# A change to a kernel

A Trainium2 kernel in Tile. Each change is traced through the code before it is run; then its result is given, and at the end why.

## The inputs

From the reference program:

~~~python
D_MODEL = 1024
BATCH = 1
SEQ = 1024
DEPTH = 2
MIX_WIDTH = D_MODEL
A_HEADS = 4
A_HEAD_DIM = MIX_WIDTH // 2 // A_HEADS
A_WIDTH = A_HEADS * A_HEAD_DIM
B_HEADS = 4
B_HEAD_DIM = MIX_WIDTH // 2 // B_HEADS
B_WIDTH = B_HEADS * B_HEAD_DIM
IN_AB = A_WIDTH + 2 * B_WIDTH
CONV_WIDTH = 31
POOL_WINDOWS = (2, 4, 8, 16)
C_GROUPS = len(POOL_WINDOWS)
C_GROUP_DIM = D_MODEL // C_GROUPS
D_FF = int(math.ceil((8 * D_MODEL / 3) / 256) * 256)
N_EVEN = (DEPTH + 1) // 2
N_ODD = DEPTH // 2
RMS_EPS = 1e-6
LN_EPS = 1e-5
kernel_name = "hybrid_fnet_conformer_poolformer_encoder"
_drawn_inputs = setup_inputs
def setup_inputs(seed: int = 0) -> dict:
    key = jax.random.key(seed)
    ks = jax.random.split(key, 20)
    f32 = jnp.float32
    nrm = lambda k, shape, fan_in: jax.random.normal(k, shape, f32) * (fan_in ** -0.5)
    gain = lambda k, shape: 1.0 + 0.05 * jax.random.normal(k, shape, f32)
    return {
        "x": jax.random.normal(ks[0], (BATCH, SEQ, D_MODEL), f32),
        "norm_mix_g": gain(ks[1], (DEPTH, D_MODEL)),
        "norm_ffn_g": gain(ks[2], (DEPTH, D_MODEL)),
        "w_in_ab": nrm(ks[3], (N_EVEN, D_MODEL, IN_AB), D_MODEL),
        "fnet_map": nrm(ks[4], (N_EVEN, A_HEADS, A_HEAD_DIM, A_HEAD_DIM), A_HEAD_DIM),
        "conv_w": nrm(ks[5], (N_EVEN, CONV_WIDTH, B_WIDTH), CONV_WIDTH),
        "conv_b": 0.02 * jax.random.normal(ks[6], (N_EVEN, B_WIDTH), f32),
        "conv_ln_g": gain(ks[7], (N_EVEN, B_WIDTH)),
        "conv_ln_b": 0.02 * jax.random.normal(ks[8], (N_EVEN, B_WIDTH), f32),
        "w_out_ab": nrm(ks[9], (N_EVEN, MIX_WIDTH, D_MODEL), MIX_WIDTH),
        "pool_map": nrm(ks[10], (N_ODD, C_GROUPS, C_GROUP_DIM, C_GROUP_DIM), C_GROUP_DIM),
        "pool_scale": 1.0 + 0.1 * jax.random.normal(ks[11], (N_ODD, D_MODEL), f32),
        "ffn_w_gate": nrm(ks[12], (DEPTH, D_MODEL, D_FF), D_MODEL),
        "ffn_w_up": nrm(ks[13], (DEPTH, D_MODEL, D_FF), D_MODEL),
        "ffn_w_down": nrm(ks[14], (DEPTH, D_FF, D_MODEL), D_FF),
        "final_g": gain(ks[15], (D_MODEL,)),
    }
def setup_inputs(seed=0):
    import zlib
    import numpy as np
    out = dict(_drawn_inputs(seed))
    spreads = {}
    factors = {'conv_b': 3.744, 'conv_ln_b': 7.314}
    for name, (base, spread) in spreads.items():
        noise = np.random.default_rng([zlib.crc32(name.encode()), seed]).standard_normal(out[name].shape)
        drawn = base * np.exp(spread * noise) if base else spread * noise
        out[name] = __import__('jax').numpy.asarray(drawn.astype(out[name].dtype))
    for name, factor in factors.items():
        out[name] = (out[name] * factor).astype(out[name].dtype)
    return out
~~~

## The kernel

This version passes the check below.

~~~python
import math
from contextlib import ExitStack
import numpy as np
import concourse.bass as bass
import concourse.tile as tile
from concourse import mybir
from concourse._compat import with_exitstack
F32 = mybir.dt.float32
F32R = mybir.dt.float32r
AF = mybir.ActivationFunctionType
ALU = mybir.AluOpType
PSUM = bass.MemoryType.PSUM
P = 128
S = 1024
D = 1024
KD = D // P
FF = 2816
NF = FF // P
TH = 512
TAPS = 31
PAD = TAPS // 2
UW = S + 2 * PAD
GROUPS = [4, 4, 4, 4, 4, 2]
WINDOWS = (2, 4, 8, 16)
RMS_EPS = 1e-6
LN_EPS = 1e-5
HALVES = (slice(0, TH), slice(TH, S))
V_MIX, V_FFN, V_FIN, V_CB, V_LG, V_LB, V_PS = 0, 16, 32, 40, 44, 48, 52
NV = 60
@with_exitstack
def trunk(ctx: ExitStack, tc: tile.TileContext, xT, vecs, cw, w_in, w_out, fmap, pmap,
          wg, wu, wd, cen_m, dft_h, dft_l, seq_h, seq_l, out):
    nc = tc.nc
    const = ctx.enter_context(tc.tile_pool(name="const", bufs=1))
    psum = ctx.enter_context(tc.tile_pool(name="psum", bufs=1, space=PSUM))
    arena = ctx.enter_context(tc.tile_pool(name="arena", bufs=1))
    def big(name, dt=F32, shape=(P, 1024)):
        return arena.tile(list(shape), dt, tag="big", name=name, bufs=30)
    def wide(name, cols=UW, dt=F32):
        return arena.tile([P, cols], dt, tag="wide", name=name, bufs=4)
    def half(name, dt=F32):
        return arena.tile([P, TH], dt, tag="half", name=name, bufs=14)
    def bank():
        return psum.tile([P, TH], F32, tag="ps", name="ps", bufs=6)
    TT = nc.vector.tensor_tensor
    STT = nc.vector.scalar_tensor_tensor
    vec = const.tile([P, NV], F32, name="vec")
    nc.scalar.dma_start(vec, vecs)
    cwt = const.tile([P, 4, TAPS], F32, name="cwt")
    nc.scalar.dma_start(cwt, cw)
    ones = const.tile([P, P], F32, name="ones")
    nc.vector.memset(ones, 1.0 / P)
    onesd = const.tile([P, P], F32, name="onesd")
    nc.vector.memset(onesd, 1.0 / D)
    cen = const.tile([P, P], F32, name="cen")
    nc.scalar.dma_start(cen, cen_m)
    eps = const.tile([P, 2], F32, name="eps")
    nc.vector.memset(eps[:, 0:1], RMS_EPS)
    nc.vector.memset(eps[:, 1:2], LN_EPS)
    gneg = const.tile([P, NV], F32, name="gneg")
    nc.vector.tensor_scalar(out=gneg, in0=vec, scalar1=-0.5, scalar2=None, op0=ALU.mult)
    def split(hi, lo, src, eng=None):
        nc.scalar.copy(hi, src)
        (eng or nc.vector).tensor_tensor(out=lo, in0=src, in1=hi.bitcast(F32), op=ALU.subtract)
    def mm3(ps, lhs, rhs, start, stop):
        (lh, ll), (rh, rl) = lhs, rhs
        nc.tensor.matmul(ps, lh, rh, start=start, stop=False)
        nc.tensor.matmul(ps, lh, rl, start=False, stop=False)
        nc.tensor.matmul(ps, ll, rh, start=False, stop=stop)
    def load_w(src, cols=1024, eng=None):
        raw = arena.tile([P, 1024], F32, tag="raw", name="raw", bufs=3)
        nc.sync.dma_start(raw[:, :cols], src)
        wh = arena.tile([P, 1024], F32R, tag="w", name="wh", bufs=6)
        wl = arena.tile([P, 1024], F32R, tag="w", name="wl", bufs=6)
        split(wh[:, :cols], wl[:, :cols], raw[:, :cols], eng)
        return wh, wl
    def wslice(w, i):
        return w[0][:, i * P:(i + 1) * P], w[1][:, i * P:(i + 1) * P]
    def rsqrt2(ps, e):
        y, v = half("y"), half("v")
        nc.scalar.activation(y, ps, AF.Abs_reciprocal_sqrt, bias=eps[:, e:e + 1])
        STT(out=v, in0=ps, scalar=(RMS_EPS, LN_EPS)[e], in1=y, op0=ALU.add, op1=ALU.mult)
        TT(out=v, in0=v, in1=y, op=ALU.mult)
        STT(out=v, in0=v, scalar=-3.0, in1=y, op0=ALU.add, op1=ALU.mult)
        return v
    def sq_acc(acc, src, first):
        if first:
            nc.scalar.activation(acc, src, AF.Square)
        else:
            sq = half("sq")
            nc.scalar.activation(sq, src, AF.Square)
            TT(out=acc, in0=acc, in1=sq, op=ALU.add)
    def inv_from(acc):
        ps = bank()
        nc.tensor.matmul(ps, onesd, acc, start=True, stop=True)
        return rsqrt2(ps, 0)
    def inv_rms(xs, t):
        acc = half("acc")
        for k in range(KD):
            sq_acc(acc, xs[k][:, HALVES[t]], k == 0)
        return inv_from(acc)
    gx_h = [big(f"gxh{k}", F32R) for k in range(KD)]
    gx_l = [big(f"gxl{k}", F32R) for k in range(KD)]
    def load_x(t):
        hs = HALVES[t]
        acc = half("acc")
        for k in range(KD):
            xin = half("xin")
            nc.sync.dma_start(xin, xT[k][:, hs])
            g = gneg[:, V_MIX + k:V_MIX + k + 1]
            nc.scalar.activation(gx_h[k][:, hs], xin, AF.Copy, scale=g)
            STT(out=gx_l[k][:, hs], in0=xin, scalar=g, in1=gx_h[k][:, hs].bitcast(F32),
                op0=ALU.mult, op1=ALU.subtract)
            sq_acc(acc, xin, k == 0)
        return inv_from(acc)
    def in_w(m):
        return load_w(w_in[m])
    def in_mm(w, t):
        ps = bank()
        for k in range(KD):
            mm3(ps, wslice(w, k), (gx_h[k][:, HALVES[t]], gx_l[k][:, HALVES[t]]), k == 0, k == KD - 1)
        return ps
    invs = [None, None]
    us = [wide(f"u{c}") for c in range(4)]
    for u in us:
        nc.gpsimd.memset(u[:, 0:PAD], 0.0)
        nc.gpsimd.memset(u[:, PAD + S:UW], 0.0)
    def vg(c, t, wv, wgt):
        pv, pg = in_mm(wv, t), in_mm(wgt, t)
        vt, g = half("vt"), half("g")
        TT(out=vt, in0=pv, in1=invs[t], op=ALU.mult)
        TT(out=g, in0=pg, in1=invs[t], op=ALU.mult)
        nc.scalar.activation(g, g, AF.Sigmoid)
        TT(out=us[c][:, PAD + t * TH:PAD + (t + 1) * TH], in0=vt, in1=g, op=ALU.mult)
    wv = in_w(4)
    invs[0] = load_x(0)
    wgt = in_w(8)
    vg(0, 0, wv, wgt)
    invs[1] = load_x(1)
    vg(0, 1, wv, wgt)
    for c in range(1, 4):
        w1 = in_w(4 + c), in_w(8 + c)
        for t in range(2):
            vg(c, t, *w1)
    df_hl = half("df_hl", F32R)
    df_h, df_l = df_hl[:, 0:2 * P], df_hl[:, 2 * P:4 * P]
    nc.gpsimd.dma_start(df_h, dft_h)
    nc.gpsimd.dma_start(df_l, dft_l)
    fm_h, fm_l = load_w(fmap, 512)
    tb_h = [big(f"tbh{i}", F32R, (P, 2, 4, P)) for i in range(2)]
    tb_l = [big(f"tbl{i}", F32R, (P, 2, 4, P)) for i in range(2)]
    for i in range(2):
        ps = bank()
        mm3(ps, (df_h[:, i * P:(i + 1) * P], df_l[:, i * P:(i + 1) * P]),
            (fm_h[:, :512], fm_l[:, :512]), True, True)
        psv = ps.rearrange("p (h e) -> p h e", h=4)
        for hh in range(2):
            pv = psv[:, 2 * hh:2 * hh + 2, :]
            nc.scalar.copy(tb_h[hh][:, :, i, :], pv)
            TT(out=tb_l[hh][:, :, i, :], in0=pv, in1=tb_h[hh][:, :, i, :].bitcast(F32), op=ALU.subtract)
    for dst in tb_h + tb_l:
        nc.vector.tensor_scalar(out=dst[:, :, 2:4, :], in0=dst[:, :, 0:2, :].bitcast(F32),
                                scalar1=-1.0, scalar2=None, op0=ALU.mult)
    sq_h, sq_l = [None] * 4, [None] * 4
    def load_seq(c):
        sq_h[c], sq_l[c] = big(f"sqh{c}", F32R), big(f"sql{c}", F32R)
        nc.gpsimd.dma_start(sq_h[c], seq_h[c])
        nc.gpsimd.dma_start(sq_l[c], seq_l[c])
    load_seq(0)
    load_seq(1)
    z_h, z_l = [], []
    for h in range(4):
        w = in_w(h)
        at = big("at")
        for t in range(2):
            TT(out=at[:, HALVES[t]], in0=in_mm(w, t), in1=invs[t], op=ALU.mult)
        zs = half("zs")
        z_h.append(big("zh", F32R))
        z_l.append(big("zl", F32R))
        q = [at[:, a * 256:(a + 1) * 256] for a in range(4)]
        z0, z1 = zs[:, 0:256], zs[:, 256:512]
        TT(out=z0, in0=q[0], in1=q[2], op=ALU.add)
        TT(out=z1, in0=q[1], in1=q[3], op=ALU.add)
        TT(out=q[0], in0=q[0], in1=q[2], op=ALU.subtract)
        TT(out=q[1], in0=q[1], in1=q[3], op=ALU.subtract)
        TT(out=q[2], in0=z0, in1=z1, op=ALU.add)
        TT(out=q[3], in0=z0, in1=z1, op=ALU.subtract)
        split(z_h[h], z_l[h], at)
    load_seq(2)
    load_seq(3)
    PLAN = ([(2, 1)], [(0, 1), (1, 2)], [(3, 1)], [(0, 1), (1, 0)])
    yb_h = [big(f"ybh{k}", F32R) for k in range(4)] + [None] * 4
    yb_l = [big(f"ybl{k}", F32R) for k in range(4)] + [None] * 4
    for cp in range(2):
        for h in range(4):
            yv_h = yb_h[h].rearrange("p (d c) -> p c d", c=4)
            yv_l = yb_l[h].rearrange("p (d c) -> p c d", c=4)
            wcs = []
            for c in (2 * cp, 2 * cp + 1):
                ps = bank()
                psv = ps.rearrange("p (j n) -> p j n", j=2)
                for j in range(2):
                    n = len(PLAN[c])
                    for i, (zi, tb) in enumerate(PLAN[c]):
                        o = zi * 256 + j * P
                        rhs = tuple(tt[h // 2][:, h % 2, tb:tb + 2, :].rearrange("p a e -> p (a e)")
                                    for tt in (tb_h, tb_l))
                        mm3(psv[:, j, :], (z_h[h][:, o:o + P], z_l[h][:, o:o + P]), rhs, i == 0, i == n - 1)
                wh, wl = half("wch", F32R), half("wcl", F32R)
                nc.scalar.copy(wh, ps)
                TT(out=wl, in0=ps, in1=wh.bitcast(F32), op=ALU.subtract)
                wcs.append((wh, wl))
            ps = bank()
            psv = ps.rearrange("p (c n) -> p c n", c=2)
            for ci, (wh, wl) in enumerate(wcs):
                c = 2 * cp + ci
                n = 0
                for j in range(2):
                    for r in range(2):
                        o = (j * 2 + r) * P
                        g = (r * 2 + j) * 256
                        mm3(psv[:, ci, :], (wh[:, o:o + P], wl[:, o:o + P]),
                            (sq_h[c][:, g:g + 256], sq_l[c][:, g:g + 256]), n == 0, n == 3)
                        n += 1
            nc.scalar.copy(yv_h[:, 2 * cp:2 * cp + 2, :], psv)
            TT(out=yv_l[:, 2 * cp:2 * cp + 2, :], in0=psv,
               in1=yv_h[:, 2 * cp:2 * cp + 2, :].bitcast(F32), op=ALU.subtract)
    xs = [big(f"x{k}") for k in range(KD)]
    for k in range(KD):
        nc.sync.dma_start(xs[k], xT[k])
    def op_one(hf, w, m, t):
        ks = range(4 * hf, 4 * hf + 4)
        ps = bank()
        for k in ks:
            mm3(ps, wslice(w, (k % 4) * 2 + m % 2),
                (yb_h[k][:, HALVES[t]], yb_l[k][:, HALVES[t]]), k == ks[0], k == ks[-1])
        TT(out=xs[m][:, HALVES[t]], in0=ps, in1=xs[m][:, HALVES[t]], op=ALU.add)
    for mp in range(4):
        w = load_w(w_out[mp])
        for m in (2 * mp, 2 * mp + 1):
            for t in range(2):
                op_one(0, w, m, t)
    def conv_dve(c):
        acc = psum.tile([P, S], F32, tag="acc", name="acc", bufs=1)
        cv = []
        for i in range(TAPS - 1):
            wv = cwt[:, c, i:i + 1]
            src = us[c][:, i:i + S]
            if i == 0:
                nc.vector.tensor_scalar(out=acc, in0=src, scalar1=wv,
                                        scalar2=vec[:, V_CB + c:V_CB + c + 1],
                                        op0=ALU.mult, op1=ALU.add)
            else:
                STT(out=acc, in0=src, scalar=wv, in1=acc, op0=ALU.mult, op1=ALU.add)
        for t in range(2):
            cv.append(half("cv"))
            o = TAPS - 1 + t * TH
            STT(out=cv[t], in0=us[c][:, o:o + TH], scalar=cwt[:, c, TAPS - 1:TAPS],
                in1=acc[:, HALVES[t]], op0=ALU.mult, op1=ALU.add)
        return cv
    def conv_pool(c):
        cv = []
        for t in range(2):
            a = half("cv")
            cv.append(a)
            for i in range(TAPS):
                wv = cwt[:, c, i:i + 1]
                src = us[c][:, i + t * TH:i + (t + 1) * TH]
                if i == 0:
                    nc.scalar.activation(a, src, AF.Identity, scale=wv, bias=vec[:, V_CB + c:V_CB + c + 1])
                else:
                    pr = arena.tile([P, TH], F32, tag="pr", name="pr", bufs=2)
                    nc.scalar.activation(pr, src, AF.Copy, scale=wv)
                    nc.gpsimd.tensor_tensor(out=a, in0=a, in1=pr, op=ALU.add)
        return cv
    def conv_ln(c, cv):
        yb_h[4 + c], yb_l[4 + c] = big(f"ybh{4 + c}", F32R), big(f"ybl{4 + c}", F32R)
        for t in range(2):
            hs = HALVES[t]
            ps = bank()
            nc.tensor.matmul(ps, cen, cv[t], start=True, stop=True)
            sq = half("sq")
            nc.scalar.activation(sq, ps, AF.Square)
            ps2 = bank()
            nc.tensor.matmul(ps2, ones, sq, start=True, stop=True)
            rs = rsqrt2(ps2, 1)
            TT(out=rs, in0=ps, in1=rs, op=ALU.mult)
            sv = half("sv")
            nc.scalar.activation(sv, rs, AF.Silu, bias=vec[:, V_LB + c:V_LB + c + 1],
                                 scale=gneg[:, V_LG + c:V_LG + c + 1])
            split(yb_h[4 + c][:, hs], yb_l[4 + c][:, hs], sv)
    cvs = [conv_pool(0)] + [None] * 3
    for c in range(1, 4):
        cvs[c] = conv_dve(c)
        conv_ln(c, cvs[c])
        if c == 1:
            conv_ln(0, cvs[0])
    for t in range(2):
        for mp in range(4):
            w = load_w(w_out[4 + mp])
            for m in (2 * mp, 2 * mp + 1):
                op_one(1, w, m, t)
    def ffn(layer):
        h_h = [big(f"hh{k}", F32R) for k in range(KD)]
        h_l = [big(f"hl{k}", F32R) for k in range(KD)]
        gcol = V_FFN + 8 * layer
        for t in range(2):
            inv = inv_rms(xs, t)
            for k in range(KD):
                hf = half("hf")
                STT(out=hf, in0=xs[k][:, HALVES[t]], scalar=gneg[:, gcol + k:gcol + k + 1],
                    in1=inv, op0=ALU.mult, op1=ALU.mult)
                split(h_h[k][:, HALVES[t]], h_l[k][:, HALVES[t]], hf)
        acts = {}
        def gate_up(f):
            g_w = load_w(wg[layer, f])
            u_w = load_w(wu[layer, f])
            alloc = wide if f % 4 == 0 else big
            a_h, a_l = alloc("ah", dt=F32R), alloc("al", dt=F32R)
            acts[f] = (a_h, a_l)
            for t in range(2):
                hs = HALVES[t]
                pg, pu = bank(), bank()
                for ps, w in ((pg, g_w), (pu, u_w)):
                    for k in range(KD):
                        mm3(ps, wslice(w, k), (h_h[k][:, hs], h_l[k][:, hs]), k == 0, k == KD - 1)
                s = half("s")
                nc.scalar.activation(s, pg, AF.Silu)
                TT(out=s, in0=pu, in1=s, op=ALU.mult)
                split(a_h[:, hs], a_l[:, hs], s)
        offs = [sum(GROUPS[:i]) for i in range(len(GROUPS))]
        def down(gi):
            gk = GROUPS[gi]
            base = offs[gi] * P * D
            def wload(mp):
                n = P * gk * 256
                src = wd[layer, base + mp * n:base + (mp + 1) * n].rearrange("(p q) -> p q", p=P)
                return load_w(src, gk * 256)
            def one(w, m, t):
                hs = HALVES[t]
                ps = bank()
                for i in range(gk):
                    a_h, a_l = acts[offs[gi] + i]
                    mm3(ps, wslice(w, i * 2 + m % 2), (a_h[:, hs], a_l[:, hs]), i == 0, i == gk - 1)
                TT(out=xs[m][:, hs], in0=ps, in1=xs[m][:, hs], op=ALU.add)
            if gi == len(GROUPS) - 1:
                for t in range(2):
                    for mp in range(4):
                        w = wload(mp)
                        for m in (2 * mp, 2 * mp + 1):
                            one(w, m, t)
            else:
                for mp in range(4):
                    w = wload(mp)
                    for m in (2 * mp, 2 * mp + 1):
                        for t in range(2):
                            one(w, m, t)
        ends = {offs[i] + GROUPS[i] - 1: i for i in range(len(GROUPS))}
        for f in range(NF):
            gate_up(f)
            if f - 1 in ends:
                down(ends[f - 1])
        down(len(GROUPS) - 1)
    ffn(0)
    invs = [inv_rms(xs, t) for t in range(2)]
    M = 8
    HW = S + 2 * M
    for g, w in enumerate(WINDOWS):
        pw = load_w(pmap[g], 512)
        pairs = []
        for kk in range(2):
            k = 2 * g + kk
            hp = wide("hp", HW)
            nc.gpsimd.memset(hp[:, 0:M], 0.0)
            nc.gpsimd.memset(hp[:, M + S:HW], 0.0)
            for t in range(2):
                STT(out=hp[:, M + t * TH:M + (t + 1) * TH], in0=xs[k][:, HALVES[t]],
                    scalar=gneg[:, V_MIX + 8 + k:V_MIX + 8 + k + 1], in1=invs[t],
                    op0=ALU.mult, op1=ALU.mult)
            cur, width, step = hp, HW, 1
            while step < w:
                nxt = wide("pw", HW)
                width -= step
                TT(out=nxt[:, 0:width], in0=cur[:, 0:width], in1=cur[:, step:step + width], op=ALU.add)
                cur, step = nxt, 2 * step
            off = M - w // 2
            d = big("pd")
            hv = hp[:, M:M + S]
            STT(out=d, in0=cur[:, off:off + S], scalar=1.0 / w, in1=hv, op0=ALU.mult, op1=ALU.subtract)
            for pos in list(range(w // 2)) + list(range(S - w // 2 + 1, S)):
                cnt = min(pos + w // 2, S) - max(pos - w // 2, 0)
                STT(out=d[:, pos:pos + 1], in0=cur[:, off + pos:off + pos + 1], scalar=1.0 / cnt,
                    in1=hv[:, pos:pos + 1], op0=ALU.mult, op1=ALU.subtract)
            dh, dl = big("dh", F32R), big("dl", F32R)
            split(dh, dl, d)
            pairs.append((dh, dl))
        for mi in range(2):
            m = 2 * g + mi
            for t in range(2):
                hs = HALVES[t]
                ps = bank()
                for kk in range(2):
                    mm3(ps, wslice(pw, kk * 2 + mi), (pairs[kk][0][:, hs], pairs[kk][1][:, hs]),
                        kk == 0, kk == 1)
                STT(out=xs[m][:, hs], in0=ps, scalar=vec[:, V_PS + m:V_PS + m + 1], in1=xs[m][:, hs],
                    op0=ALU.mult, op1=ALU.add)
    ffn(1)
    for t in range(2):
        hs = HALVES[t]
        inv = inv_rms(xs, t)
        for k in range(KD):
            o = half("o")
            STT(out=o, in0=xs[k][:, hs], scalar=gneg[:, V_FIN + k:V_FIN + k + 1], in1=inv,
                op0=ALU.mult, op1=ALU.mult)
            nc.sync.dma_start(out[k][:, hs], o)
def _round_f32r(a):
    b = np.ascontiguousarray(a, np.float32).view(np.uint32).astype(np.uint64)
    b = (b + 0x7FF + ((b >> 12) & 1)) & 0xFFFFF000
    return b.astype(np.uint32).view(np.float32)
def _pair(a):
    hi = _round_f32r(a.astype(np.float32))
    return hi, (a.astype(np.float32) - hi).astype(np.float32)
def _tables():
    i = np.arange(P)
    ang = 2.0 * np.pi * np.outer(i, i) / P
    norm = 1.0 / math.sqrt(S * P)
    dft = np.concatenate([np.sin(ang), np.cos(ang)], 1)
    b = np.arange(256)
    d = np.arange(256)
    blocks = []
    for c in range(4):
        th = 2.0 * np.pi * ((np.outer(b, 4 * d + c)) % S) / S
        for fn in (np.cos, np.sin):
            m = fn(th) * norm
            for j in range(2):
                blocks.append(m[j * P:(j + 1) * P])
    seq = np.concatenate(blocks, 1).reshape(P, 4, 1024).transpose(1, 0, 2)
    return _pair(dft) + _pair(seq)
def _cols(v):
    return np.ascontiguousarray(v.reshape(-1, P).T)
def kernel(**inputs):
    import concourse.bacc as _bacc
    from concourse.bass_utils import run_bass_kernel_spmd as _run
    f = {k: np.ascontiguousarray(v) for k, v in inputs.items()}
    a = {}
    a["xT"] = np.ascontiguousarray(f["x"][0].T).reshape(KD, P, S)
    a["vecs"] = np.concatenate(
        [_cols(f["norm_mix_g"]), _cols(f["norm_ffn_g"]), _cols(f["final_g"]), _cols(f["conv_b"]),
         _cols(f["conv_ln_g"]), _cols(f["conv_ln_b"]), _cols(f["pool_scale"])], 1)
    a["cw"] = np.ascontiguousarray(f["conv_w"][0].reshape(TAPS, 4, P).transpose(2, 1, 0))
    def tiles(w, mw):
        k, m = w.shape
        return np.ascontiguousarray(
            w.reshape(k // P, P, m // mw, mw).transpose(2, 1, 0, 3)).reshape(m // mw, P, k // P * mw)
    a["w_in"] = tiles(f["w_in_ab"][0], P)
    wo = f["w_out_ab"][0]
    a["w_out"] = np.concatenate([tiles(wo[:512], 256), tiles(wo[512:], 256)], 0)
    a["fmap"] = np.ascontiguousarray(f["fnet_map"][0].transpose(1, 0, 2)).reshape(P, 512)
    a["pmap"] = np.stack([tiles(f["pool_map"][0, g], 256)[0] for g in range(4)])
    a["wg"] = np.stack([tiles(f["ffn_w_gate"][l], P) for l in range(2)])
    a["wu"] = np.stack([tiles(f["ffn_w_up"][l], P) for l in range(2)])
    wd = []
    for l in range(2):
        parts, o = [], 0
        for g in GROUPS:
            parts.append(tiles(f["ffn_w_down"][l, o * P:(o + g) * P], 256).reshape(-1))
            o += g
        wd.append(np.concatenate(parts))
    a["wd"] = np.stack(wd)
    a["cen"] = (np.eye(P) - 1.0 / P).astype(np.float32)
    a["dft_h"], a["dft_l"], a["seq_h"], a["seq_l"] = _tables()
    nc = _bacc.Bacc("TRN2", target_bir_lowering=False, num_devices=1)
    arrays, args = {}, []
    for name, v in a.items():
        v = np.ascontiguousarray(v)
        arrays[f"in_{name}"] = v
        args.append(nc.dram_tensor(f"in_{name}", v.shape, mybir.dt.from_np(v.dtype), kind="ExternalInput").ap())
    args.append(nc.dram_tensor("out_0", (KD, P, S), F32, kind="ExternalOutput").ap())
    with tile.TileContext(nc) as tc:
        trunk(tc, *args)
    r = _run(nc, [arrays], core_ids=[0])
    got = np.asarray(r.results[0]["out_0"]).reshape(D, S)
    return np.ascontiguousarray(got.T).reshape(1, S, D)
~~~

## The check

Each version is built for the chip and then run in the instruction-level simulator with its race detector on. The run must end, and the outputs must be finite and agree with the reference within bounds. A version can fail by a data race, a semaphore race, a deadlock, NaN or inf, wrong values, a read of memory that it has not written, or a refusal by the build. The simulator fills memory that was never written with NaN and refuses most reads of bytes that still belong to an earlier tile. Tile gives a tile its slot at its first write; tiles of one tag take their slots in the order in which the code first writes them, while other ready work may be reordered; a deadlock over slots is found when the kernel is built. The race detector takes semaphore waits and drains, with what follows from them, as order. Queue order serves between TensorE's matmuls and transposes, except in the row-tile case below; on another engine it does not order a compute instruction's write after an earlier compute instruction's read, whatever the distance. It also counts as data races, when nothing orders them, two engines on one PSUM bank and 32-partition quadrant, reads included; two matmuls from different row tiles of one tiling mode into one bank and quadrant; and two Pool instructions in which different Q7 cores both read or both write the same 16 partitions, the cores being counted from each operand's start partition. A wait on an engine's compute instruction covers its earlier compute instructions. Most reads of SBUF or PSUM bytes last written under another tensor's name are refused, padding included.

## Change 1, to the kernel above

~~~diff
--- before.py
+++ after.py
@@ -45,15 +45,15 @@
     TT = nc.vector.tensor_tensor
     STT = nc.vector.scalar_tensor_tensor
     vec = const.tile([P, NV], F32, name="vec")
-    nc.scalar.dma_start(vec, vecs)
+    nc.gpsimd.dma_start(vec, vecs)
     cwt = const.tile([P, 4, TAPS], F32, name="cwt")
-    nc.scalar.dma_start(cwt, cw)
+    nc.gpsimd.dma_start(cwt, cw)
     ones = const.tile([P, P], F32, name="ones")
     nc.vector.memset(ones, 1.0 / P)
     onesd = const.tile([P, P], F32, name="onesd")
     nc.vector.memset(onesd, 1.0 / D)
     cen = const.tile([P, P], F32, name="cen")
-    nc.scalar.dma_start(cen, cen_m)
+    nc.gpsimd.dma_start(cen, cen_m)
     eps = const.tile([P, 2], F32, name="eps")
     nc.vector.memset(eps[:, 0:1], RMS_EPS)
     nc.vector.memset(eps[:, 1:2], LN_EPS)
@@ -67,9 +67,9 @@
         nc.tensor.matmul(ps, lh, rh, start=start, stop=False)
         nc.tensor.matmul(ps, lh, rl, start=False, stop=False)
         nc.tensor.matmul(ps, ll, rh, start=False, stop=stop)
-    def load_w(src, cols=1024, eng=None):
+    def load_w(src, cols=1024, eng=None, q=nc.sync):
         raw = arena.tile([P, 1024], F32, tag="raw", name="raw", bufs=3)
-        nc.sync.dma_start(raw[:, :cols], src)
+        q.dma_start(raw[:, :cols], src)
         wh = arena.tile([P, 1024], F32R, tag="w", name="wh", bufs=6)
         wl = arena.tile([P, 1024], F32R, tag="w", name="wl", bufs=6)
         split(wh[:, :cols], wl[:, :cols], raw[:, :cols], eng)
@@ -101,20 +101,26 @@
         return inv_from(acc)
     gx_h = [big(f"gxh{k}", F32R) for k in range(KD)]
     gx_l = [big(f"gxl{k}", F32R) for k in range(KD)]
-    def load_x(t):
+    def load_x(t, eng):
+        xin = []
+        for k in range(KD):
+            xin.append(half("xin"))
+            eng.dma_start(xin[k], xT[k][:, HALVES[t]])
+        return xin
+    def split_x(t, xin):
         hs = HALVES[t]
+        for k in range(KD):
+            g = gneg[:, V_MIX + k:V_MIX + k + 1]
+            nc.scalar.activation(gx_h[k][:, hs], xin[k], AF.Copy, scale=g)
+            STT(out=gx_l[k][:, hs], in0=xin[k], scalar=g, in1=gx_h[k][:, hs].bitcast(F32),
+                op0=ALU.mult, op1=ALU.subtract)
+    def acc_x(xin):
         acc = half("acc")
         for k in range(KD):
-            xin = half("xin")
-            nc.sync.dma_start(xin, xT[k][:, hs])
-            g = gneg[:, V_MIX + k:V_MIX + k + 1]
-            nc.scalar.activation(gx_h[k][:, hs], xin, AF.Copy, scale=g)
-            STT(out=gx_l[k][:, hs], in0=xin, scalar=g, in1=gx_h[k][:, hs].bitcast(F32),
-                op0=ALU.mult, op1=ALU.subtract)
-            sq_acc(acc, xin, k == 0)
-        return inv_from(acc)
-    def in_w(m):
-        return load_w(w_in[m])
+            sq_acc(acc, xin[k], k == 0)
+        return acc
+    def in_w(m, q=nc.sync):
+        return load_w(w_in[m], q=q)
     def in_mm(w, t):
         ps = bank()
         for k in range(KD):
@@ -126,18 +132,29 @@
         nc.gpsimd.memset(u[:, 0:PAD], 0.0)
         nc.gpsimd.memset(u[:, PAD + S:UW], 0.0)
     def vg(c, t, wv, wgt):
-        pv, pg = in_mm(wv, t), in_mm(wgt, t)
+        vg_evac(c, t, in_mm(wv, t), in_mm(wgt, t))
+    def vg_evac(c, t, pv, pg):
         vt, g = half("vt"), half("g")
         TT(out=vt, in0=pv, in1=invs[t], op=ALU.mult)
         TT(out=g, in0=pg, in1=invs[t], op=ALU.mult)
         nc.scalar.activation(g, g, AF.Sigmoid)
         TT(out=us[c][:, PAD + t * TH:PAD + (t + 1) * TH], in0=vt, in1=g, op=ALU.mult)
-    wv = in_w(4)
-    invs[0] = load_x(0)
-    wgt = in_w(8)
-    vg(0, 0, wv, wgt)
-    invs[1] = load_x(1)
-    vg(0, 1, wv, wgt)
+    xin0 = load_x(0, nc.sync)
+    wv = in_w(4, nc.scalar)
+    split_x(0, xin0)
+    pv = [in_mm(wv, 0)]
+    wgt = in_w(8, nc.scalar)
+    xin1 = load_x(1, nc.sync)
+    pg = [in_mm(wgt, 0)]
+    acc = acc_x(xin0)
+    split_x(1, xin1)
+    pv.append(in_mm(wv, 1))
+    invs[0] = inv_from(acc)
+    acc = acc_x(xin1)
+    pg.append(in_mm(wgt, 1))
+    invs[1] = inv_from(acc)
+    for t in range(2):
+        vg_evac(0, t, pv[t], pg[t])
     for c in range(1, 4):
         w1 = in_w(4 + c), in_w(8 + c)
         for t in range(2):
~~~

### Trace

1. Diff, hunk by hunk.
 - `vec`, `cwt` and `cen` loads move from the scalar queue to `nc.gpsimd.dma_start`. SBUF tiles of the `const` pool, shapes unchanged.
 - `load_w` gains `q=nc.sync`, the queue that loads `raw` (tag `raw`, 3 slots). Tag `w` (6 slots) is unchanged.
 - `load_x` becomes three functions: `load_x(t, eng)` (eight DMAs into eight `half("xin")` tiles), `split_x` (writes `gx_h`, `gx_l`), `acc_x` (`half("acc")`, plus `half("sq")` inside `sq_acc`). `in_w` passes `q`.
 - `vg` is cut into the matmuls and `vg_evac`. The start-up sequence for c = 0 is reordered. Tags touched: `half` (14 slots), `ps` (6 banks), `raw`, `w`.

2. Queues of the constant loads. `nc.gpsimd.dma_start(vec, vecs)` is F32 to F32, DRAM to SBUF. The Trainium skill's DMA page ties only transpose, accumulate and cast to one kind of queue, so this plain load is legal on GpSimd. First reader: `nc.vector.tensor_scalar(out=gneg, in0=vec, ...)`. The write and read name the same tile, so Tile puts a wait between the DMA and the reader whichever queue issued it. `cwt` is first read in `conv_pool(0)` and `cen` in `conv_ln`, each under its own name. This closes.

3. `load_w(..., q=nc.sync)`. Is the default bound at a point where `nc` exists? `nc = tc.nc` is the first line of `trunk`, and the `def` comes after it. `load_w(fmap, 512)` still uses sync. `in_w(4, nc.scalar)` issues an HWDGE load on the scalar queue, then `split` reads `raw[:, :cols]` under the same tile. Slots: `wv` takes raw 1 and w 1-2, `wgt` takes raw 2 and w 3-4. The c = 1 weights then take w 5-6 and, for the second pair, need w 1-2, released by `in_mm(wv, 1)`, which is earlier in the code and does not depend on them. This closes.

4. PSUM banks under the new order. The `ps` tiles are first written in the order: pv0, pg0, pv1, the bank of `inv_from(acc)` for t = 0, pg1, the bank of `inv_from(acc)` for t = 1. That is 6 tiles against `bufs=6`. With `acc` in `conv_dve` at two banks the total is 8 banks, as before. pv0 and pg0 are held until `vg_evac(0, 0, ...)`. The seventh bank request, from `vg(1, 0, ...)`, comes after both `vg_evac` calls in the code and can take a bank that `rsqrt2` or `vg_evac` has released. No cycle arises among the banks.

5. Values. `split_x` does the same activation and STT as before on the same halves of `gx_h[k]`. `in_mm(wv, 0)` reads `gx_h[k][:, HALVES[0]]`, written by `split_x(0, xin0)` just above. `in_mm(wv, 1)` follows `split_x(1, xin1)`. `vg_evac` reads `invs[t]`, both assigned before its loop. The arithmetic is unchanged if the sequence runs.

6. Tag `half`, 14 slots. Does the new lifetime of the `xin` tiles fit? No `half` tile is written before this block: `df_hl` comes later, and `rsqrt2` and `sq_acc` are only called from here on. First writes in code order:
 - `load_x(0, nc.sync)`: xin0[0] to xin0[7] take slots 1 to 8.
 - `in_w`, `split_x(0, xin0)`, `in_mm(wv, 0)`: no `half` tile.
 - `load_x(1, nc.sync)`: xin1[0] to xin1[5] take slots 9 to 14. xin1[6] is the fifteenth tile and xin1[7] the sixteenth.
 - `acc = acc_x(xin0)`: `half("acc")` is the seventeenth, and `sq` tiles follow.

7. What frees a slot for xin1[6]? The earliest candidate is xin0[0]. Its accessors are the DMA, the `AF.Copy` activation and the STT of `split_x(0, xin0)`, and then `sq_acc(acc, xin[k], k == 0)` of `acc_x(xin0)`. A tile's release depends on all its accessors, so after `split_x` alone xin0[0] is still held. For k = 0 the last reader is `nc.scalar.activation(acc, src, AF.Square)`, whose output is the new `acc` tile of the same tag.

8. Can that Square run while xin1[6] is waiting? Its output is the first write of `acc`, so it must get a `half` slot. In tag order `acc` comes after xin1[6] and xin1[7]. So xin1[6] waits for the release of xin0[0]; that release waits for the Square; the Square waits for a slot for `acc`; and `acc` is behind xin1[6]. Middle trip k = 3: xin0[3] is released by a Square into an `sq` tile, further behind still. Last trip k = 7: the same.

9. Could one of xin1[0..5] free a slot instead? Their last reader is `acc_x(xin1)`, which comes after `inv_from(acc)` of t = 0 and writes its own new `acc` tile. That is later still. So none of the 14 held tiles can be released without a new `half` tile.

10. Does reordering of other ready work help? `split_x`, the matmuls and the weight loads may go ahead, but they take or free no `half` slot. The order of first writes inside the tag is fixed, and the loads have no input dependence, so the six xin1 DMAs are placed and fill the pool. In the earlier code each `xin` was read by its Square in the same trip, after `acc` had been placed at k = 0, so at most a few were held at once. The new order raises the need to 16 xin plus `acc` plus `sq`, which is 18 against 14. The cycle holds on every schedule.

11. Weighing. Queue moves, banks, `raw`, `w` and values close in steps 2 to 5. The cycle over `half` slots in steps 6 to 10 is certain and is met while the scheduler places slots, before any instruction runs. The forecast is a deadlock over slots, found when the kernel is built.

Verdict before the run: it deadlocks (chance of passing: 3 in 100).

### Result

The version deadlocked.

~~~text
DeadlockException: Deadlock detected!
Tile xin_188 (needed by I-189, InstDMACopy from kernel.py::108) is waiting for a slot of tag 'half' of pool 'arena' (bufs=14); all of that tag's slots are held by xin_107, xin_109, xin_111, xin_113, xin_115, xin_117, xin_119, xin_121, xin_176, xin_178, xin_180, xin_182, xin_184, xin_186.
Tile wh_365 (needed by I-367, InstTensorCopy from kernel.py::63) is waiting for a slot of tag 'w' of pool 'arena' (bufs=6); all of that tag's slots are held by wh_125, wh_172, wh_359, wl_126, wl_173, wl_360.
Tile raw_605 (needed by I-606, InstDMACopy from kernel.py::72) is waiting for a slot of tag 'raw' (without tag= or offset=, a tile's tag is its name) of pool 'arena' (bufs=3); all of that tag's slots are held by raw_363, raw_481, raw_487.
If the tiles on a line above must be live at the same time, raise bufs= for their tag or give some of them another tag.
  line 496, in kernel: with tile.TileContext(nc) as tc:
~~~

## Trying a fix

Steps 6 to 8 found this: xin_188 is the seventh tile of the second load, and the 14 'half' holders are xin_107 to xin_121 (eight) and xin_176 to xin_186 (six). Second-half inputs need slots outside that tag; 'big' has them, 'half' cannot grow much in SBUF.

~~~diff
--- before.py
+++ after.py
@@ -105,5 +105,5 @@
         xin = []
         for k in range(KD):
-            xin.append(half("xin"))
+            xin.append(half("xin") if t == 0 else big("xin", shape=(P, TH)))
             eng.dma_start(xin[k], xT[k][:, HALVES[t]])
         return xin
~~~

Tag `half` then holds eight `xin0` tiles when `acc` is placed, so the Squares run and release them. Tag `big` holds 16 `gx` tiles and eight `xin1` tiles, 24 of 30, and no pool grows. The four `tb` tiles and one `load_seq` pair fill it; later pairs wait on `acc_x(xin1)`, which needs no `big` slot. The `w` and `raw` waits should follow away. Six banks are full until `vg_evac`, the main remaining risk. Chance of passing: 91 in 100.

The patched version passed the check.

The build no longer meets the slot deadlock, and the outputs agree in the simulator; the patched version was not run on a chip. The patch cures the fault and keeps both early loads, but holds eight `big` slots until `acc_x(xin1)` has read them. "Second-half inputs need slots outside that tag" is false: by the same count, `acc_x(xin0)` ahead of `load_x(1, nc.sync)` would also remove the cycle, though that order was not built. "Six banks are full until `vg_evac`" is false: `rsqrt2` frees two earlier.

## Why change 1 failed

Tiles of one tag are first written in code order, and a slot is freed only after all its tile's accessors, so, where no other held tile of the tag can be released, the last accessor's own output must not queue behind tiles waiting for the slot. The order is the check's text; the message shows only the holders and the wait. Before the change one trip held the load and its Square, so a single `xin` preceded `acc`, and each later one was followed by its own `sq`.

On a chip. The build stops while the instructions are being ordered, so no program exists and nothing reaches a chip.

The trace in hindsight. Steps 6 to 9 decided it, and they hold.

Step 10 is false in "which is 18 against 14": once `acc` is placed, the k = 0 Square releases `xin0[0]`, whose slot the first `sq` can take, so 17 would do. Step 10 also says "`split_x`, the matmuls and the weight loads may go ahead"; the second `split_x` can finish only six of its eight tiles, so `in_mm(wv, 1)` and `in_mm(wgt, 1)` cannot complete. The waits on `w` and `raw` likely follow from that, and neither tag was changed in the patched version, which passed.

To carry over. When a per-tile load-and-consume loop is split into a load-all loop and a later consume loop, find the held tile that can be freed first, count the tiles of the tag held or first written before its last reader, including that reader's own output if it shares the tag, and compare with `bufs`.
